# A change to a kernel

A Trainium2 kernel in raw Bass. Each change is traced through the code before it is run; then its result is given, and at the end why.

## The inputs

From the reference program:

~~~python
D_MODEL = 1024
BATCH = 1
SEQ = 256
DEPTH = 2
N_A_LAYERS = DEPTH // 2
N_B_LAYERS = DEPTH - N_A_LAYERS
Q_BLOCK = 128
NEG_INF = -1e30
NORM_EPS = 1e-6
NSA_HEADS = 16
NSA_GROUPS = 4
NSA_HPG = NSA_HEADS // NSA_GROUPS
NSA_DH = 64
CMP_BLOCK = 32
CMP_STRIDE = 16
CMP_HIDDEN = 256
SLC_BLOCK = 64
SLC_TOP = 16
WINDOW = 512
FORCE_SCORE = 1e4
NSA_IN_WIDTH = NSA_HEADS * NSA_DH + 6 * NSA_GROUPS * NSA_DH + 3 * NSA_HEADS
MLA_HEADS = 8
QK_NOPE = 128
QK_ROPE = 64
MLA_V = 128
Q_LORA = 384
KV_LORA = 256
ROPE_THETA = 10000.0
FFN_HIDDEN = -(-8 * D_MODEL // (3 * 256)) * 256
_gather_bg = jax.vmap(jax.vmap(lambda src, idx: src[idx]))
N_MIXERS = 2
D_FF = 2816
CONV_WIDTH = 31
N_HEADS = 8
HEAD_DIM = 64
QK_WIDTH = N_HEADS * 2 * HEAD_DIM
V_WIDTH = N_HEADS * 2 * HEAD_DIM
RMS_EPS = 1e-6
SUBLN_EPS = 1e-5
LN_EPS = 1e-5
N_CONV_LAYERS = (DEPTH + 1) // 2
N_ATTN_LAYERS = DEPTH // 2
_drawn_inputs = setup_inputs
def setup_inputs(seed=0):
    out = dict(first_inputs(seed))
    for name, value in second_inputs(seed + 1).items():
        if name != "x":
            out[name + "_2"] = value
    return out
def setup_inputs(seed=0):
    import zlib
    import numpy as np
    out = dict(_drawn_inputs(seed))
    spreads = {}
    factors = {'a_attn_norm': 3.271,
     'a_q_norm': 7.081,
     'a_kcmp_norm': 8.0,
     'a_kslc_norm': 8.0,
     'a_kwin_norm': 8.0,
     'a_cmp_pos_k': 8.0,
     'a_cmp_pos_v': 4.598,
     'a_cmp_k_b1': 8.0,
     'a_cmp_v_b1': 8.0,
     'kv_norm': 7.716,
     'kv_c_norm': 7.987,
     'kv_k_norm': 8.0,
     'b_attn_norm': 8.0,
     'b_q_a_norm': 8.0,
     'b_q_norm': 8.0,
     'conv_b_pw1_2': 21.299,
     'conv_ln_b_2': 22.686,
     'attn_lambda_q1_2': 30.94,
     'attn_subln_g_2': 21.968,
     'ffn_norm_pre_2': 6.706,
     'ffn_norm_post_2': 8.0,
     'mix_norm_pre_2': 4.996,
     'mix_norm_post_2': 6.871,
     'conv_b_dw_2': 8.0,
     'conv_ln_g_2': 8.0,
     'conv_b_pw2_2': 8.0,
     'attn_lambda_q2_2': 8.0,
     'attn_lambda_k2_2': 8.0}
    for name, (base, spread) in spreads.items():
        noise = np.random.default_rng([zlib.crc32(name.encode()), seed]).standard_normal(out[name].shape)
        drawn = base * np.exp(spread * noise) if base else spread * noise
        out[name] = jnp.asarray(drawn.astype(out[name].dtype))
    for name, factor in factors.items():
        out[name] = (out[name] * factor).astype(out[name].dtype)
    return out
~~~

## The kernel

This version passes the check below. Parts that the changes do not touch are left out, as marked.

~~~python
from contextlib import ExitStack
import numpy as np
import concourse.bass as bass
from concourse import mybir
ALU = mybir.AluOpType
ACT = mybir.ActivationFunctionType
F32 = mybir.dt.float32
F32R = mybir.dt.float32r
AX = mybir.AxisListType.X
P = 128
T = 256
NT = T // P
D = 1024
DC = D // P
# ... lines 15 to 17 left out
H1, G1, DH = 16, 4, 64
CMP_BLOCK, CMP_STRIDE, CMP_HIDDEN = 32, 16, 256
NCMP = (T - CMP_BLOCK) // CMP_STRIDE + 1
GJ = G1 * NCMP
IN_W = H1 * DH + 6 * G1 * DH + 3 * H1
COL_KC, COL_VC, COL_KS, COL_VS, COL_KW, COL_VW, COL_G = (H1 * DH + i * G1 * DH for i in range(7))
# ... lines 24 to 28 left out
TAPS = 31
# ... lines 30 to 35 left out
UNIT, UA = 3072, 2048
PITCH = UNIT // DC
U_IN, U_CMP, U_OUT, U_F1 = 0, 7, 10, 13
# ... lines 39 to 47 left out
CO, _at = {}, 0
for _n, _w in COLS:
    CO[_n] = _at
    _at += _w
NCOLS = _at
# ... lines 53 to 59 left out
NCONST = _at
NORM = 62
NKEEP = KO["biasc"]
# ... lines 63 to 78 left out
def projection_plan():
    plan, last, flip, eva, evd = {}, {}, 0, 0, 0
    for u in sorted(STEPS):
# ... lines 82 to 87 left out
        before = max([last.get(b, -1) for row in banks for b in row])
        added = any(b <= u < b + 3 for b in ADDED)
        eva += not added
        evd += not (added and any(u == b + 2 for b in ADDED))
        plan[u] = (banks, before, eva, evd)
        for row in banks:
# ... lines 94 to 100 stand in the diff
RD, _at = {}, 0
for _n, _w in ROUNDS:
    RD[_n] = _at
# ... lines 104 to 108 left out
NITEM = {"nsa": 2 * H1, "mla": H2, "diff": 2 * H3}
# ... lines 110 to 116 left out
def item_blocks(kind, i):
    if kind == "nsa":
        return [(b, k) for b in range(2) for k in range(i % 2 + 1)]
    if kind == "mla":
        return [(0, 0), (1, 0), (1, 1)]
    return [(0, 0), (0, 1)]
def build(nc, stream, cols_d, rows_d, wide_d, x_d, const_d, out_d, upto=10):
    ctx = ExitStack()
    with ctx:
        def sb(name, shape, dt=F32):
            return ctx.enter_context(nc.sbuf_tensor(name, shape, dt))
        def sem(name):
            return ctx.enter_context(nc.semaphore(name))
        raw = sb("raw", [P, 2, UNIT])
        whi = sb("whi", [P, 2, UNIT], F32R)
        wlo = sb("wlo", [P, 2, UNIT], F32R)
# ... lines 133 to 137 left out
        tr = sb("tr", [P, 8192])
        att = sb("att", [P, 3072])
# ... lines 140 to 142 left out
        cols = sb("cols", [P, NCOLS])
        rows = sb("rows", [P, NROWS])
        const = sb("const", [P, NKEEP])
        gates = sb("gates", [P, NT, 48])
        ss = sb("ss", [P, 64])
# ... lines 148 to 154 left out
        kcz = sb("kcz", [P, 2, GJ])
# ... lines 156 to 160 left out
        bank = [ctx.enter_context(nc.psum_tensor(f"bank{i}", [P, 512], F32)) for i in range(8)]
        acc, tp, gub = bank[0:4], bank[4:6], bank[6:8]
# ... lines 163 to 166 left out
        biasc = wide[:, :, :].rearrange("p a n -> p (a n)")[:, 0:NCONST - NKEEP]
        p1 = proj[:, 0:NT * IN_W].rearrange("p (t n) -> p t n", t=NT)
# ... lines 169 to 178 left out
        for c in range(CONV_DVE, 8):
            k = 0
            while k < TAPS:
                part = [room > 0 for room in left].index(True)
                cnt = min(TAPS - k, left[part])
                diag_runs.append((c, k, cnt, part, diag[part].shape[1] - left[part]))
                left[part] -= cnt
                k += cnt
# ... lines 187 to 198 stand in the diff
        kT2 = tr[:, 2048:4096].rearrange("p (c n) -> p c n", c=8)
        qpe = att[:, 0:1024].rearrange("p (t h n) -> p t h n", t=NT, h=H2)
        qpT = tr[:, 4096:5120].rearrange("p (c n) -> p c n", c=4)
        kpT = tr[:, 5120:6144].rearrange("p (c n) -> p c n", c=4)
# ... lines 203 to 212 left out
        s_ldx, s_ldc, s_ldk, s_ldr = sem("x_loaded"), sem("cols_loaded"), sem("const_loaded"), sem("rows_loaded")
# ... lines 214 to 218 left out
        s_loa, s_lob = sem("lo_a_done"), sem("lo_b_done")
        s_usea, s_useb = sem("piece_a_used"), sem("piece_b_used")
# ... lines 221 to 225 left out
        s_tr = sem("transposed")
        s_tf = [sem("transpose_bank_taken_0"), sem("transpose_bank_taken_1")]
        s_thi = sem("operand_hi_done")
        s_eva, s_evd = sem("step_taken_by_act"), sem("step_taken_by_dve")
# ... lines 230 to 237 left out
        ev = {name: sem(name) for name in (
            "kc2_ready", "blk_ready", "sq1_ready", "ss1_ready", "qn_ready", "kd_ready", "q1_ready", "k1_ready",
            "hx_ready", "gelu_in", "gelu_sig", "gelu_ready", "w2_done", "kcmp_sq", "kcd_ready", "kcz_ready",
            "gates_ready", "cs0", "cs1", "cm0", "cm1", "ce0", "ce1", "cp0", "cp1", "kz_zeroed", "v2_sq",
            "ckv_ready", "qa_ready", "ckv_sq", "qa_sq", "qk2_sq", "qk2_ss", "k2n_ready", "q2n_ready", "kpe_ready",
            "diagonals_ready", "conv_summed", "conv_early", "sum_ready",
# ... lines 244 to 246 left out
        plan = projection_plan()
# ... lines 248 to 250 left out
        def pw1_ready(eng, u, m, c):
            if m == 0:
                eng.wait_ge(s_pw, sum(1 for w in PW1 for mm, q in enumerate(w) if mm == 0 and q % 2 and q <= 2 * c + 1))
            elif m == 1:
                eng.wait_ge(s_usea, u + 1)
            else:
                eng.wait_ge(s_useb, u + 1)
        @block.sync
        def _(sp):
            sp.dma_start(x[:, :, :], x_d.rearrange("(t p) n -> p t n", p=P)).then_inc(s_ldx, 16)
            sp.dma_start(raw[:, 0, 0:UA], stream[0, :, 0:UA]).then_inc(s_lda[0], 16)
            sp.dma_start(cols[:, :], cols_d).then_inc(s_ldc, 16)
            sp.dma_start(const[:, :], const_d[:, 0:NKEEP]).then_inc(s_ldk, 16)
            sp.dma_start(raw[:, 0, UA:UNIT], stream[0, :, UA:UNIT]).then_inc(s_ldb[0], 16)
            sp.dma_start(raw[:, 1, 0:UA], stream[1, :, 0:UA]).then_inc(s_lda[1], 16)
            sp.dma_start(raw[:, 1, UA:UNIT], stream[1, :, UA:UNIT]).then_inc(s_ldb[1], 16)
            sp.dma_start(rows[:, :], rows_d[0].partition_broadcast(P)).then_inc(s_ldr, 16)
            sp.dma_start(biasc, const_d[:, NKEEP:NCONST]).then_inc(s_ldbc, 16)
            with sp.Fori(1, units // 2) as i:
                for j in range(2):
                    sp.wait_ge(s_loa, i * 2 + (j - 1))
                    sp.dma_start(raw[:, j, 0:UA], stream[i * 2 + j, :, 0:UA]).then_inc(s_lda[j], 16)
                    sp.wait_ge(s_lob, i * 2 + (j - 1))
                    sp.dma_start(raw[:, j, UA:UNIT], stream[i * 2 + j, :, UA:UNIT]).then_inc(s_ldb[j], 16)
            for j in range(2):
                sp.wait_ge(s_lda[j], 16 * (units // 2))
                sp.wait_ge(s_ldb[j], 16 * (units // 2))
            sp.wait_ge(s_x, 4 * upto)
            sp.dma_start(out_d.rearrange("(t p) n -> p t n", p=P), x[:, :, :]).then_inc(s_out, 16)
# ... lines 280 to 285 stand in the diff
                if n == 2:
                    pool.wait_ge(s_ldk, 16)
                    pool.wait_ge(s_ldc, 16)
# ... lines 289 to 291 left out
                    for c, k, cnt, part, at in diag_runs:
                        ins = nc.gpsimd.tensor_tensor(
                            diag[part][:, at:at + cnt, :], ident.unsqueeze(1).to_broadcast([P, cnt, P]),
                            dw[:, c, k:k + cnt].unsqueeze(2).to_broadcast([P, cnt, P]), ALU.mult)
# ... lines 296 to 301 stand in the diff
            n = dict(own=0, thi=0)
            def own(ins):
                n["own"] += 1
                ins.then_inc(s_act, 1)
                act.wait_ge(s_act, n["own"])
            def hi_a(u, i=0):
                s = u % 2
                act.wait_ge(s_lda[s], i * 16 + 16 * (u // 2 + 1))
                if u >= 2:
                    act.wait_ge(s_usea, i * 2 + (u - 1))
                nc.scalar.activation(whi[:, s, 0:UA], raw[:, s, 0:UA], ACT.Copy).then_inc(s_hia, 1)
            def hi_b(u, i=0):
                s = u % 2
                act.wait_ge(s_ldb[s], i * 16 + 16 * (u // 2 + 1))
                if u >= 2:
                    act.wait_ge(s_useb, i * 2 + (u - 1))
                nc.scalar.activation(whi[:, s, UA:UNIT], raw[:, s, UA:UNIT], ACT.Copy).then_inc(s_hib, 1)
            def step(u, dst=None, m=None, first=False):
                hi_b(u)
                hi_a(u + 1)
                if first:
                    norm(m)
                if dst is not None:
                    banks = plan[u][0]
                    act.wait_ge(s_useb, u + 1)
                    if m is not None:
                        act.wait_ge(s_rs, RSTD[f"n{m}"] + 1)
                    for j, (c, w) in enumerate(STEPS[u][2]):
                        ins = nc.scalar.activation(dst(0, u, c, w), acc[banks[0][j]][:, 0:w], ACT.Copy,
                                                   scale=1.0 if m is None else rs[:, NORM:NORM + 1])
                    ins.then_inc(s_eva, 1)
# ... lines 333 to 347 left out
            def operand(name, chunks, free):
                if free:
                    act.wait_ge(s_useb, free)
                for a in range(0, len(chunks), 2):
                    r = RD[name] + a // 2
                    act.wait_ge(s_tr, r + 1)
# ... lines 354 to 371 left out
            def post_ffn(k, f):
                for n_, q in enumerate((0, 2, 1, 3)):
                    if n_ < 3:
                        act.wait_ge(s_fin, 3 * FUNITS.index(f) + n_ + 1)
                    else:
                        act.wait_ge(s_useb, f + FC)
# ... lines 378 to 388 left out
            def attention(kind):
                base, cnt = ITEM0[kind], NITEM[kind]
                def post(i):
                    g = base + i
                    if kind == "nsa" and i % 4 == 3:
                        act.wait_ge(s_pv, g + 1)
                        nc.scalar.activation(hthi[:, i // 4, :], gub[(i // 4) % 2][:, 0:T], ACT.Copy).then_inc(s_oh, 1)
                    if kind == "mla":
                        act.wait_ge(s_pv, g + 1)
                        nc.scalar.activation(hthi[:, i, :], gub[i % 2][:, 0:T], ACT.Copy).then_inc(s_oh, 1)
                    if kind == "diff":
                        act.wait_ge(s_pv, g + 1)
                        nc.scalar.activation(diff_o[:, i % 2, (i // 2) * P:(i // 2 + 1) * P], gub[g % 2][:, 0:P],
                                             ACT.Copy).then_inc(s_od, 1)
                for i in range(cnt + 2):
                    g = base + i
                    if i < cnt:
                        act.wait_ge(s_bia, g + 1)
                        act.wait_ge(s_tr, RD[kind] + max(i - 1, 0))
# ... lines 408 to 413 left out
                    if 1 <= i <= cnt:
                        g, r = base + i - 1, RD[kind] + i - 1
                        w = P * len(item_blocks(kind, i - 1))
                        act.wait_ge(s_tr, r + 1)
                        if g >= 2:
                            act.wait_ge(s_pv, g - 1)
                        nc.scalar.activation(s_pt[:, g % 2, 0:w], tp[r % 2][:, 0:w], ACT.Copy).then_inc(s_tf[r % 2], 1)
                    if i >= 2:
                        post(i - 2)
            hi_a(0)
            act.wait_ge(s_ldc, 16)
            act.wait_ge(s_ldk, 16)
# ... lines 426 to 431 stand in the diff
                nc.scalar.activation(sq1[:, t, 0:1024], p1[:, t, 0:1024], ACT.Square)
                ins = nc.scalar.activation(
# ... lines 434 to 452 stand in the diff
                if r == 0:
                    act.wait_ge(ev["kz_zeroed"], 1)
                g0 = 2 * r
                name = "kslc_norm" if r < 2 else "kwin_norm"
                for m in range(2):
                    ins = nc.scalar.activation(
                        kz[m * 64:(m + 1) * 64, m, g0:g0 + 2, :],
                        tp[rr % 2][m * 64:(m + 1) * 64, :].rearrange("p (a n) -> p a n", a=2), ACT.Copy,
                        scale=cols[m * 64:(m + 1) * 64, CO[name]:CO[name] + 1])
                ins.then_inc(s_tf[rr % 2], 1)
# ... lines 463 to 468 stand in the diff
            r = RD["kcmp"]
            act.wait_ge(s_tr, r + 1)
            for m in range(2):
                ins = nc.scalar.activation(kcz[m * 64:(m + 1) * 64, m, :], tp[r % 2][m * 64:(m + 1) * 64, 0:GJ], ACT.Copy,
                                           scale=cols[m * 64:(m + 1) * 64, CO["kcmp_norm"]:CO["kcmp_norm"] + 1])
# ... lines 474 to 482 stand in the diff
                    nc.scalar.activation(pct[t][:, 4 * q:4 * q + 4, :],
                                         tp[r % 2][0:GJ, :].rearrange("p (h n) -> p h n", h=4), ACT.Copy)\
                        .then_inc(s_tf[r % 2], 1)
            attention("nsa")
# ... lines 487 to 497 left out
            act.wait_ge(s_evd, plan[U_KVA][3])
            act.wait_ge(s_eva, plan[U_KVA][2])
# ... lines 500 to 506 left out
            act.wait_ge(s_evd, plan[U_QA][3])
            act.wait_ge(s_eva, plan[U_QA][2])
# ... lines 509 to 518 left out
            act.wait_ge(s_evd, plan[U_QB + 1][3])
            act.wait_ge(s_eva, plan[U_QB + 1][2])
# ... lines 521 to 528 left out
            for r in range(4):
                rr = RD["k2"] + r
                act.wait_ge(s_tr, rr + 1)
                nc.scalar.activation(kT2[:, 2 * r:2 * r + 2, :], tp[rr % 2][:, :].rearrange("p (a n) -> p a n", a=2),
                                     ACT.Copy, scale=col("knope")).then_inc(s_tf[rr % 2], 1)
            for r in range(2):
                rr = RD["kpe"] + r
                act.wait_ge(s_tr, rr + 1)
                nc.scalar.activation(kpT[:, 2 * r:2 * r + 2, :], tp[rr % 2][:, :].rearrange("p (a n) -> p a n", a=2),
                                     ACT.Copy).then_inc(s_tf[rr % 2], 1)
# ... lines 539 to 631 left out
        def _(pe):
            def mm3(out, whi_, wlo_, mhi, mlo, start, stop):
                nc.tensor.matmul(out, whi_, mhi, start=start, stop=False)
                nc.tensor.matmul(out, whi_, mlo, start=False, stop=False)
                return nc.tensor.matmul(out, wlo_, mhi, start=False, stop=stop)
# ... lines 637 to 639 left out
            def rounds(name, cnt, per, blocks):
                for q in range(cnt):
                    r = RD[name] + q
                    bank_free(r)
                    for j, (rows_out, width, src) in enumerate(blocks(q)):
                        ins = nc.tensor.transpose(tp[r % 2][0:rows_out, j * per:j * per + width], src,
                                                  const[0:width, KO["ident"]:KO["ident"] + width])
                    ins.then_inc(s_tr, 1)
# ... lines 648 to 684 left out
            def step(u, k0=0, ready=None):
                kk, pitch, pieces = STEPS[u]
                s, end = u % 2, pieces[-1][0] + pieces[-1][1]
                banks, before, _, _ = plan[u]
                if before >= 0:
                    pe.wait_ge(s_eva, plan[before][2])
                    pe.wait_ge(s_evd, plan[before][3])
                pe.wait_ge(s_loa, u + 1)
                used_a = b_ready = False
                for k in range(kk):
                    if ready is not None:
                        ready(k)
                    if k * pitch + end > UA and not b_ready:
                        pe.wait_ge(s_lob, u + 1)
                        b_ready = True
                    for t in range(NT):
                        for j, (c, w) in enumerate(pieces):
                            sl = slice(k * pitch + c, k * pitch + c + w)
                            lhs = slice(t * P, (t + 1) * P)
                            ins = mm3(acc[banks[t][j]][:, 0:w], hthi[:, k0 + k, lhs], htlo[:, k0 + k, lhs],
                                      whi[:, s, sl], wlo[:, s, sl], k == 0, k == kk - 1)
                    if (k + 1) * pitch >= UA and not used_a:
                        ins.then_inc(s_usea, 1)
                        used_a = True
                ins.then_inc(s_useb, 1)
            def gate_up(f, c, i=0, ready=None):
                s, b = (f + c) % 2, c % 2
                pe.wait_ge(s_loa, i * 2 + (f + c + 1))
                for half in range(2):
                    for k in range(DC):
                        if ready is not None and half == 0:
                            ready(k)
                        at = half * 1024 + k * P
# ... lines 718 to 759 left out
            def attention(kind):
                base, cnt = ITEM0[kind], NITEM[kind]
                def scores(i):
                    g = base + i
                    if g >= 4:
                        pe.wait_ge(s_bia, g - 3)
                    b = acc[g % 4]
                    if kind == "nsa":
                        h, t = i // 2, i % 2
                        nk = P * (t + 1)
                        for br in range(2):
                            ins = nc.tensor.matmul(b[:, br * T:br * T + nk], qT[:, h // 2, t * P:(t + 1) * P],
                                                   kz[:, h % 2, br * G1 + h // 4, 0:nk], start=True, stop=True)
                    elif kind == "mla":
                        o = (i % 2) * ROPE
                        for t in range(NT):
                            nc.tensor.matmul(b[:, t * T:(t + 1) * T], qT[:, i, t * P:(t + 1) * P], kT2[:, i, :],
                                             start=True, stop=False)
                            ins = nc.tensor.matmul(b[:, t * T:(t + 1) * T], qpT[o:o + ROPE, i // 2, t * P:(t + 1) * P],
                                                   kpT[o:o + ROPE, i // 2, :], start=False, stop=True)
                    else:
                        h, t = i // 2, i % 2
                        for m in range(2):
                            ins = nc.tensor.matmul(b[:, m * T:(m + 1) * T], qT[:, h, t * P:(t + 1) * P], kz[:, m, h, :],
                                                   start=True, stop=True)
                    ins.then_inc(s_sco, 1)
                def transposes(i):
# ... lines 787 to 792 left out
                    ins.then_inc(s_tr, 1)
                def values(i):
                    g, r = base + i, RD[kind] + i
                    pe.wait_ge(s_tf[r % 2], r // 2 + 1)
                    blocks = item_blocks(kind, i)
# ... lines 798 to 814 left out
                    else:
                        h = i // 2
                        if i >= 2:
                            pe.wait_ge(s_od, i - 1)
                        for k in range(NT):
                            ins = nc.tensor.matmul(gub[g % 2][:, 0:P], pt(k), p3[:, k, 2048 + h * P:2048 + (h + 1) * P],
# ... lines 821 to 863 stand in the diff
            rounds("k1", 4, P, lambda q: [(P, P, kd[:, t, g, :, :].rearrange("p d n -> p (d n)"))
                                          for g in (2 * q, 2 * q + 1) for t in range(NT)])
            pe.wait_ge(ev["gelu_ready"], 1)
            for v in range(2):
                for half in range(2):
                    ins = nc.tensor.matmul(gub[0][0:GJ, v * DH:(v + 1) * DH], att[:, 720 + (2 * v + half) * GJ:720 + (2 * v + half + 1) * GJ],
                                           cols[:, CO["w2"] + (2 * v + half) * DH:CO["w2"] + (2 * v + half + 1) * DH],
                                           start=half == 0, stop=half == 1)
            ins.then_inc(ev["w2_done"], 1)
            pe.wait_ge(ev["kcd_ready"], 1)
# ... lines 874 to 888 stand in the diff
            pe.wait_ge(s_ol, 8)
            for u in range(U_OUT, U_OUT + 3):
                step(u)
# ... lines 892 to 931 left out
            for w, chunks in enumerate(PW1):
# ... lines 933 to 935 left out
                for m, q in enumerate(chunks):
                    if m == 2:
                        pe.wait_ge(s_lob, u + 1)
                    if q % 2 == 0 and q >= 4:
                        pe.wait_ge(s_cgu, q // 2 - 1)
                    for k in range(DC):
                        if q == 0:
                            ready(k)
                        at = m * 1024 + k * P
# ... lines 945 to 980 left out
            step(U_PW2, ready=lambda k: pe.wait_ge(ev["conv_lo"], k // 2 + 1) if k % 2 == 0 else None)
# ... lines 982 to 994 left out
            pe.wait_ge(s_eva, plan[U_QKV + 7][2])
            pe.wait_ge(s_evd, plan[U_QKV + 7][3])
# ... lines 997 to 1010 left out
        def _(dve):
            n = dict(own=0)
            V = nc.vector
            def own(ins):
                n["own"] += 1
                ins.then_inc(s_dve, 1)
                dve.wait_ge(s_dve, n["own"])
            def lo_a(u, i=0):
                s = u % 2
                dve.wait_ge(s_hia, i * 2 + (u + 1))
                V.tensor_tensor(wlo[:, s, 0:UA], raw[:, s, 0:UA], whi[:, s, 0:UA].bitcast(F32), ALU.subtract)\
                    .then_inc(s_loa, 1)
            def lo_b(u, i=0):
                s = u % 2
# ... lines 1025 to 1033 stand in the diff
                dve.wait_ge(s_useb, u + 1)
                if dst is not None:
                    for j, (c, w) in enumerate(STEPS[u][2]):
                        src = acc[banks[1][j]][:, 0:w]
                        out = dst(1, u, c, w)
                        if m is None:
                            ins = V.tensor_copy(out, src)
                        else:
                            ins = V.tensor_scalar(out, src, rs[:, NORM + 1:NORM + 2], None, ALU.mult)
                    ins.then_inc(s_evd, 1)
            def add_steps(first):
                for u in range(first, first + 3):
# ... lines 1046 to 1051 left out
                    if u < first + 2:
                        ins.then_inc(s_evd, 1)
            def rstd(name, cnt, r=P, at=0):
                dve.wait_ge(s_std, RSTD[name] + 1)
                V.reciprocal(rs[0:r, at:at + cnt], std[0:r, at:at + cnt]).then_inc(s_rs, 1)
                dve.wait_ge(s_rs, RSTD[name] + 1)
            def norm_rows(name, m):
                rstd(f"n{m}", 2, at=NORM)
                r = RD[name]
                dve.wait_ge(s_tr, r + 1)
                V.tensor_copy(rb[:, :], tp[r % 2][:, 0:T]).then_inc(s_tf[r % 2], 1)
                dve.wait_ge(s_tf[r % 2], r // 2 + 1)
            def operand(name, chunks):
                for a in range(0, len(chunks), 2):
# ... lines 1066 to 1071 left out
                    ins.then_inc(s_tf[r % 2], 1)
            both = rb[:, :].unsqueeze(1).to_broadcast([P, 2, T])
            def ffn(fi, m):
                f = FUNITS[fi]
                def chunk(j, i=0, first=False):
# ... lines 1077 to 1079 left out
                    dve.wait_ge(s_usea, i * 2 + (f + j + 1))
# ... lines 1081 to 1085 left out
                    dve.wait_ge(s_useb, i * 2 + (f + j - 1))
# ... lines 1087 to 1124 left out
            def post_mixer(k, row):
                rstd(f"post{k}", 2)
                dve.wait_ge(s_ldw[row % 2], 16 * (row // 2 + 1))
                for j in range(2):
# ... lines 1129 to 1137 left out
                    for t in range(NT):
                        V.tensor_tensor(x[:, t, sl], x[:, t, sl], xn[:, t, sl], ALU.add).then_inc(s_x, 1)
            def attention(kind):
                base, cnt = ITEM0[kind], NITEM[kind]
                def bias(i):
# ... lines 1143 to 1147 left out
                    src = acc[g % 4][:, :].rearrange("p (b n) -> p b n", b=2)[:, :, 0:nk]
# ... lines 1149 to 1158 left out
                    V.tensor_reduce(nmax[:, g % 2, 0:2], out, AX, ALU.max, negate=True).then_inc(s_bia, 1)
# ... lines 1160 to 1193 left out
                        probs(i - 1)
                    if i >= 2:
                        post(i - 2)
# ... lines 1197 to 1239 stand in the diff
            ins.then_inc(ev["qn_ready"], 1)
            for t in range(NT):
                for b in range(2):
                    c = (COL_KS, COL_KW)[b]
                    src = p1[:, t, c:c + 256].rearrange("p (g n) -> p g n", g=G1)
                    r = rs[:, 24 * t + 16 + 4 * b:24 * t + 20 + 4 * b].unsqueeze(2).to_broadcast([P, G1, DH])
# ... lines 1246 to 1260 stand in the diff
            dve.wait_ge(ev["gelu_sig"], 1)
            V.tensor_tensor(att[:, 720:960], att[:, 480:720], att[:, 0:240], ALU.mult).then_inc(ev["gelu_ready"], 1)
            rstd("kcmp", 1, GJ)
            V.tensor_copy(vcmp[:, :], gub[0][0:GJ, DH:2 * DH])
            for d in range(2):
                ins = V.tensor_scalar(kcd[:, d, :], gub[0][0:GJ, 0:DH], rs[0:GJ, 0:1], None, ALU.mult)
            ins.then_inc(ev["kcd_ready"], 1)
# ... lines 1268 to 1285 stand in the diff
                own(V.scalar_tensor_tensor(out=cst[:, 3, :], in0=cst[:, 2, :],
                                           scalar=const[:, KO["valid"] + t:KO["valid"] + t + 1],
                                           in1=gates[:, t, :].rearrange("p (h n) -> p h n", n=3)[:, :, 0],
# ... lines 1289 to 1330 left out
                ins = V.tensor_tensor(kv[:, t, :, 0:NOPE], kv[:, t, :, 0:NOPE], per_head(8 * t, NOPE), ALU.mult)
            ins.then_inc(ev["k2n_ready"], 1)
            for t in range(NT):
# ... lines 1334 to 1339 stand in the diff
            for t in range(NT):
                V.tensor_tensor(kpe[:, t, :, :], kpe[:, t, :, :], on_heads(rows[:, RO["kpe"]:RO["kpe"] + ROPE], ROPE), ALU.mult)
                ins = V.tensor_tensor(q2[:, t, :, NOPE:], q2[:, t, :, NOPE:], on_heads(rows[:, RO["qpe"]:RO["qpe"] + ROPE], ROPE), ALU.mult)
# ... lines 1343 to 1360 left out
            for r in range(4):
                rr = RD["q2"] + r
                dve.wait_ge(s_tr, rr + 1)
                V.tensor_scalar(qT[:, 2 * r:2 * r + 2, :], tp[rr % 2][:, :].rearrange("p (a n) -> p a n", a=2),
                                col("qnope"), None, ALU.mult).then_inc(s_tf[rr % 2], 1)
            for r in range(2):
                rr = RD["qpe"] + r
                dve.wait_ge(s_tr, rr + 1)
                V.tensor_copy(qpT[:, 2 * r:2 * r + 2, :], tp[rr % 2][:, :].rearrange("p (a n) -> p a n", a=2))\
                    .then_inc(s_tf[rr % 2], 1)
# ... lines 1371 to 1400 left out
            for w, chunks in enumerate(PW1):
# ... lines 1402 to 1406 left out
                for m, q in enumerate(chunks):
                    if q % 2:
# ... lines 1409 to 1416 left out
                        V.scalar_tensor_tensor(out=conv_u[:, c, PAD:PAD + T], in0=gu[:, c % 2, 0:T], scalar=col("b_pw1", c),
                                               in1=sg[:, c % 2, :], op0=ALU.add, op1=ALU.mult).then_inc(s_glu, 1)
# ... lines 1419 to 1423 left out
            for q in range(2):
                h = slice(4 * q, 4 * q + 4)
                V.tensor_tensor(conv_c[:, h, :], conv_c[:, h, :], mean, ALU.subtract).then_inc(ev["centred"], 1)
# ... lines 1427 to 1441 left out
            dve.wait_ge(s_eva, plan[U_PW2 + 2][2])
            dve.wait_ge(s_evd, plan[U_PW2 + 2][3])
            dve.wait_ge(s_ldw[1], 16)
            V.tensor_tensor(m_out, m_out, wide[:, 1, :].unsqueeze(1).to_broadcast([P, NT, D]), ALU.add).then_inc(s_wu, 1)
# ... lines 1446 to 1452 left out
                return
            operand("op_f5", [(c, col("ffn_pre", 16 + c)) for c in range(DC)])
            ffn(4, 7)
# ... lines 1456 to 1463 stand in the diff
            operand("op_qkv", [(c, col("mix_pre", 8 + c)) for c in range(DC)])
            for u in range(U_QKV, U_QKV + 8):
                step(u, lambda t, u, c, w: p3[:, t, (u - U_QKV) * PITCH + c:(u - U_QKV) * PITCH + c + w], 8, u == U_QKV)
            for r in range(4):
                rr = RD["q3"] + r
                dve.wait_ge(s_tr, rr + 1)
                V.tensor_scalar(qT[:, 2 * r:2 * r + 2, :], tp[rr % 2][:, :].rearrange("p (a n) -> p a n", a=2),
                                DH ** -0.5, None, ALU.mult).then_inc(s_tf[rr % 2], 1)
# ... lines 1472 to 1477 left out
            V.tensor_reduce(ss[:, 0:16], xflat.rearrange("p (a n) -> p a n", n=P), AX, ALU.add).then_inc(ev["sub_ss"], 1)
            rstd("subln", 16)
            ov = proj[:, 0:2048].rearrange("p (a n) -> p a n", n=P)
            V.tensor_tensor(ov, ov, rs[:, 0:16].unsqueeze(2).to_broadcast([P, 16, P]), ALU.mult).then_inc(ev["sub_ready"], 1)
# ... lines 1482 to 1484 left out
            dve.wait_ge(s_eva, plan[U_WO + 2][2])
# ... lines 1486 to 1561 left out
def shape_constants():
# ... lines 1563 to 1570 left out
    biasc = np.full((T, H1, G1, NCMP), f(-1e30))
# ... lines 1572 to 1600 left out
~~~

## The check

Each version is built for the chip and then run in the instruction-level simulator with its race detector on. The run must end, and the outputs must be finite and agree with the reference within bounds. A version can fail by a data race, a semaphore race, a deadlock, NaN or inf, wrong values, a read of memory that it has not written, or a refusal by the build. The simulator fills memory that was never written with NaN and refuses most reads of bytes that still belong to an earlier tile. The race detector takes semaphore waits and drains, with what follows from them, as order. Queue order serves between TensorE's matmuls and transposes, except in the row-tile case below; on another engine it does not order a compute instruction's write after an earlier compute instruction's read, whatever the distance. It also counts as data races, when nothing orders them, two engines on one PSUM bank and 32-partition quadrant, reads included; two matmuls from different row tiles of one tiling mode into one bank and quadrant; and two Pool instructions in which different Q7 cores both read or both write the same 16 partitions, the cores being counted from each operand's start partition. A wait on an engine's compute instruction covers its earlier compute instructions. Most reads of SBUF or PSUM bytes last written under another tensor's name are refused, padding included.

## Change 1, to the kernel above

~~~diff
--- before.py
+++ after.py
@@ -94,7 +94,7 @@
             for b in row:
                 last[b] = u
     return plan
-ROUNDS = [("op_attn", 4), ("kcvc", 2), ("q1", 4), ("k1", 4), ("kcmp", 1), ("pc0", 4), ("pc1", 4), ("nsa", 2 * H1),
+ROUNDS = [("op_attn", 4), ("kcvc", 2), ("hx", 1), ("q1", 4), ("k1", 4), ("kcmp", 1), ("pc0", 4), ("pc1", 4), ("nsa", 2 * H1),
           ("op_f1", 4), ("r_f1", 1), ("op_kv", 4), ("op_bq", 4), ("op_ckv", 1), ("op_qa", 2), ("k2", 4), ("q2", 4),
           ("kpe", 2), ("qpe", 2), ("mla", H2), ("op_f2", 4), ("r_f2", 1), ("op_f3", 4), ("r_f3", 1), ("op_conv", 4), ("r_conv", 1), ("op_f4", 4), ("r_f4", 1),
           ("op_f5", 4), ("r_f5", 1), ("op_qkv", 4), ("q3", 4), ("k3", 4), ("diff", 2 * H3), ("op_wo", 4), ("op_f6", 4), ("r_f6", 1)]
@@ -187,12 +187,15 @@
         diff_o = proj[:, 0:NT * D].rearrange("p (t n) -> p t n", t=NT)
         qT = tr[:, 0:2048].rearrange("p (c n) -> p c n", c=8)
         kz = tr[:, 2048:6144].rearrange("p (m g n) -> p m g n", m=2, g=8)
-        sq1 = tr[:, 2048:2048 + NT * 24 * 64].rearrange("p (t n) -> p t n", t=NT)
+        sq1 = att[:, 0:NT * 24 * 64].rearrange("p (t n) -> p t n", t=NT)
         blk = tr[:, 6144:6144 + 1920]
         kd = tr[:, 6144:8192].rearrange("p (t g d n) -> p t g d n", t=NT, g=8, d=2)
         pct = [xn[0:GJ, :, :].rearrange("p t n -> p (t n)").rearrange("p (h n) -> p h n", h=H1),
                tr[0:GJ, 6144:8192].rearrange("p (h n) -> p h n", h=H1)]
         kc2 = xn[:, :, :].rearrange("p t n -> p (t n)").rearrange("p (v a b n) -> p v a b n", v=2, a=2, b=2)
+        hx = att[0:GJ, 1024:1536]
+        sc_cmp = [att[:, 0:H1 * GJ], tr[:, 6144:6144 + H1 * GJ]]
+        pr_cmp = [att[:, 1024:1024 + H1 * GJ], att[:, 2048:2048 + H1 * GJ]]
         xflat = xn[:, :, :].rearrange("p t n -> p (t n)")
         blkhi = hthi[:, :, :].rearrange("p c n -> p (c n)")[:, 0:1920]
         blklo = htlo[:, :, :].rearrange("p c n -> p (c n)")[:, 0:1920]
@@ -280,6 +283,12 @@
             sp.wait_ge(s_out, 16)
         @block.gpsimd
         def _(pool):
+            def zero_halves():
+                nc.gpsimd.memset(kz[64:128, 0, :, :], 0.0)
+                return nc.gpsimd.memset(kz[0:64, 1, :, :], 0.0)
+            nc.gpsimd.memset(kcz[64:128, 0, :], 0.0)
+            nc.gpsimd.memset(kcz[0:64, 1, :], 0.0)
+            zero_halves().then_inc(ev["kz_zeroed"], 1)
             for n in range({1: 0, 2: 0, 3: 0, 4: 0, 5: 2, 6: 4, 7: 5, 8: 6, 9: 7, 10: 7}[upto]):
                 if n == 0:
                     pool.wait_ge(ev["cm1"], 1)
@@ -296,6 +305,8 @@
                     ins.then_inc(ev["diagonals_ready"], 1)
                 if n >= 2:
                     pool.wait_ge(s_wu, n - 1)
+                if n == 4:
+                    zero_halves().then_inc(ev["kz_zeroed"], 1)
                 pool.dma_start(wide[:, n % 2, :], wide_d[n].partition_broadcast(P)).then_inc(s_ldw[n % 2], 16)
         @block.scalar
         def _(act):
@@ -426,6 +437,16 @@
             operand("op_attn", [(c, col("attn_norm", c)) for c in range(DC)], 0)
             for u in range(U_IN, U_IN + 7):
                 step(u, lambda t, u, c, w: p1[:, t, (u - U_IN) * PITCH + c:(u - U_IN) * PITCH + c + w], 0, u == U_IN)
+                if u == U_IN + 4:
+                    r = RD["kcvc"] + 1
+                    act.wait_ge(s_tr, r + 1)
+                    for b in range(2):
+                        src = tp[r % 2][64 * b:64 * b + 64, :].rearrange("p (a n) -> p a n", a=2)
+                        nc.scalar.activation(kc2[0:64, 1, :, b, :], src, ACT.Copy)
+                        ins = nc.scalar.activation(kc2[64:128, 1, :, b, 0:T - 1], src[:, :, 1:T], ACT.Copy)
+                    ins.then_inc(s_tf[r % 2], 1)
+            hi_b(U_CMP)
+            hi_a(U_CMP + 1)
             act.wait_ge(s_evd, plan[U_IN + 6][3])
             act.wait_ge(s_eva, plan[U_IN + 6][2])
             for t in range(NT):
@@ -434,19 +455,22 @@
                     sq1[:, t, 1024:1536].rearrange("p (a n) -> p a n", a=2),
                     p1[:, t, COL_KS:COL_KS + 1024].rearrange("p (a n) -> p a n", a=2)[:, :, 0:256], ACT.Square)
             ins.then_inc(ev["sq1_ready"], 1)
-            nc.scalar.activation(gates[:, :, :], p1[:, :, COL_G:COL_G + 48], ACT.Sigmoid).then_inc(ev["gates_ready"], 1)
-            hi_b(U_CMP)
-            hi_a(U_CMP + 1)
+            hi_b(U_CMP + 1)
+            hi_a(U_CMP + 2)
             act.wait_ge(ev["ss1_ready"], 1)
             sqrt("qk1", 48, DH, EPS)
-            for u in (U_CMP + 1, U_CMP + 2):
-                hi_b(u)
-                hi_a(u + 1)
-            act.wait_ge(s_usea, U_CMP + 3)
+            hi_b(U_CMP + 2)
+            hi_a(U_CMP + 3)
+            for v in range(2):
+                act.wait_ge(s_usea, U_CMP + 2 + v)
+                ins = nc.scalar.activation(hx[:, v * T:(v + 1) * T], acc[2 + v][0:GJ, 0:CMP_HIDDEN], ACT.Copy)
+            ins.then_inc(ev["hx_ready"], 1)
+            r = RD["hx"]
+            act.wait_ge(s_tr, r + 1)
             for q in range(4):
-                ins = nc.scalar.activation(att[:, q * GJ:(q + 1) * GJ], acc[q][:, 0:GJ], ACT.Identity,
+                ins = nc.scalar.activation(att[:, q * GJ:(q + 1) * GJ], tp[r % 2][:, q * GJ:(q + 1) * GJ], ACT.Identity,
                                            bias=col("b1", q))
-            ins.then_inc(ev["hx_ready"], 1)
+            ins.then_inc(s_tf[r % 2], 1)
             for r in range(4):
                 rr = RD["k1"] + r
                 act.wait_ge(s_tr, rr + 1)
@@ -463,6 +487,7 @@
             act.wait_ge(ev["gelu_in"], 1)
             nc.scalar.activation(att[:, 480:720], att[:, 240:480], ACT.Sigmoid, scale=2 * 0.7978845608028654)\
                 .then_inc(ev["gelu_sig"], 1)
+            nc.scalar.activation(gates[:, :, :], p1[:, :, COL_G:COL_G + 48], ACT.Sigmoid).then_inc(ev["gates_ready"], 1)
             act.wait_ge(ev["w2_done"], 1)
             own(nc.scalar.activation(att[0:GJ, 960:1024], gub[0][0:GJ, 0:DH], ACT.Square, accum_out=ss[0:GJ, 0:1]))
             sqrt("kcmp", 1, DH, EPS)
@@ -474,9 +499,8 @@
             ins.then_inc(s_tf[r % 2], 1)
             for t in range(NT):
                 act.wait_ge(ev[f"cm{t}"], 1)
-                if t == 1:
-                    act.wait_ge(s_tr, RD["pc0"] + 4)
-                nc.scalar.activation(att[:, 1024:1024 + H1 * GJ], att[:, 0:H1 * GJ], ACT.Exp).then_inc(ev[f"ce{t}"], 1)
+                nc.scalar.activation(pr_cmp[t], sc_cmp[t], ACT.Exp).then_inc(ev[f"ce{t}"], 1)
+            for t in range(NT):
                 for q in range(4):
                     r = RD[f"pc{t}"] + q
                     act.wait_ge(s_tr, r + 1)
@@ -821,43 +845,50 @@
                                                    start=k == 0, stop=k == NT - 1)
                     ins.then_inc(s_pv, 1)
                 scores(0)
+                scores(1)
                 for i in range(cnt + 2):
-                    if i + 1 < cnt:
-                        scores(i + 1)
+                    if i + 2 < cnt:
+                        scores(i + 2)
                     if 1 <= i <= cnt:
                         transposes(i - 1)
                     if i >= 2:
                         values(i - 2)
             pe.wait_ge(s_ldk, 16)
             step(U_IN, ready=x_operand("op_attn", 0))
-            for u in range(U_IN + 1, U_IN + 7):
+            for u in range(U_IN + 1, U_IN + 5):
                 step(u)
-            pe.wait_ge(s_eva, 7)
-            pe.wait_ge(s_evd, 7)
+            pe.wait_ge(s_eva, plan[U_IN + 3][2])
+            pe.wait_ge(s_evd, plan[U_IN + 3][3])
             rounds("kcvc", 2, P, lambda q: [(P, P, p1[:, t, COL_KC + q * T + a * P:COL_KC + q * T + (a + 1) * P])
                                             for a in range(2) for t in range(NT)])
-            pe.wait_ge(ev["blk_ready"], 1)
+            step(U_IN + 5)
+            step(U_IN + 6)
+            pe.wait_ge(s_eva, 6)
+            pe.wait_ge(s_evd, 6)
             for w in range(3):
                 u = U_CMP + w
                 s = u % 2
                 for m in range(12 if w < 2 else 8):
+                    e = 12 * w + m
+                    v = e // 16
                     if m == 0:
                         pe.wait_ge(s_loa, u + 1)
-                    if m == 8:
+                    if m == 8 or e == 30:
                         pe.wait_ge(s_lob, u + 1)
-                    e = 12 * w + m
-                    for half in range(2):
-                        at = m * CMP_HIDDEN + half * P
-                        mv = slice(e * GJ, (e + 1) * GJ)
-                        ins = mm3(acc[(e // 16) * 2 + half][:, 0:GJ], whi[:, s, at:at + P], wlo[:, s, at:at + P],
-                                  blkhi[:, mv], blklo[:, mv], e % 16 == 0, e % 16 == 15)
-                        if w == 2 and m == 7 and half == 0:
-                            pe.wait_ge(s_lob, u + 1)
-                            ins.then_inc(s_useb, 1)
+                    if e % 16 == 0:
+                        pe.wait_ge(ev["blk_ready"], v + 1)
+                    mv = slice(e * GJ, (e + 1) * GJ)
+                    at = slice(m * CMP_HIDDEN, (m + 1) * CMP_HIDDEN)
+                    ins = mm3(acc[2 + v][0:GJ, 0:CMP_HIDDEN], blkhi[:, mv], blklo[:, mv], whi[:, s, at], wlo[:, s, at],
+                              e % 16 == 0, e % 16 == 15)
+                    if e == 30:
+                        ins.then_inc(s_useb, 1)
                     if m == 7:
                         ins.then_inc(s_usea, 1)
                 if w < 2:
                     ins.then_inc(s_useb, 1)
+            pe.wait_ge(ev["hx_ready"], 1)
+            rounds("hx", 1, GJ, lambda q: [(P, GJ, hx[:, j * P:(j + 1) * P]) for j in range(4)])
             pe.wait_ge(ev["qn_ready"], 1)
             rounds("q1", 4, P, lambda q: [(P, P, p1[:, t, c * P:(c + 1) * P]) for c in (2 * q, 2 * q + 1) for t in range(NT)])
             pe.wait_ge(ev["kd_ready"], 1)
@@ -874,15 +905,13 @@
             rounds("kcmp", 1, P, lambda q: [(P, GJ, kcd[:, :, :].rearrange("p d n -> p (d n)"))])
             taken("kcmp", 1)
             for t in range(NT):
-                if t == 1:
-                    pe.wait_ge(ev["cm0"], 1)
                 for h in range(H1):
-                    ins = nc.tensor.matmul(acc[2 + h // 8][:, (h % 8) * GJ:(h % 8 + 1) * GJ], qT[:, h // 2, t * P:(t + 1) * P],
+                    ins = nc.tensor.matmul(acc[2 - 2 * t + h // 8][:, (h % 8) * GJ:(h % 8 + 1) * GJ], qT[:, h // 2, t * P:(t + 1) * P],
                                            kcz[:, h % 2, :], start=True, stop=True)
                 ins.then_inc(ev[f"cs{t}"], 1)
             for t in range(NT):
                 pe.wait_ge(ev[f"cp{t}"], 1)
-                rounds(f"pc{t}", 4, P, lambda q: [(GJ, P, att[:, 1024 + (4 * q + j) * GJ:1024 + (4 * q + j + 1) * GJ])
+                rounds(f"pc{t}", 4, P, lambda q: [(GJ, P, pr_cmp[t][:, (4 * q + j) * GJ:(4 * q + j + 1) * GJ])
                                                   for j in range(4)])
             taken("pc1", 4)
             attention("nsa")
@@ -1025,9 +1054,11 @@
                 dve.wait_ge(s_hib, i * 2 + (u + 1))
                 V.tensor_tensor(wlo[:, s, UA:UNIT], raw[:, s, UA:UNIT], whi[:, s, UA:UNIT].bitcast(F32), ALU.subtract)\
                     .then_inc(s_lob, 1)
-            def step(u, dst=None, m=None, first=False):
+            def step(u, dst=None, m=None, first=False, between=None):
                 lo_b(u)
                 lo_a(u + 1)
+                if between is not None:
+                    between()
                 if first:
                     rstd(f"n{m}", 2, at=NORM)
                 banks = plan[u][0]
@@ -1197,43 +1228,46 @@
             lo_a(0)
             dve.wait_ge(s_ldc, 16)
             dve.wait_ge(s_ldk, 16)
-            dve.wait_ge(s_ldr, 16)
             operand("op_attn", [(c, col("attn_norm", c)) for c in range(DC)])
+            def blocks():
+                dve.wait_ge(s_tf[(RD["kcvc"] + 1) % 2], (RD["kcvc"] + 1) // 2 + 1)
+                for v in range(2):
+                    for half in range(2):
+                        src = kc2[:, v, :, :, :].rearrange("p a b n -> p (a b) n").rearrange("p g (j c r) -> p g j c r", c=8, r=2)
+                        src = src[:, :, half:half + NCMP, :, 0].rearrange("p g j c -> p c g j")
+                        at = (v * 16 + half * 8) * GJ
+                        pos = cols[:, CO["pos"] + v * 16 + half * 8:CO["pos"] + v * 16 + half * 8 + 8]
+                        ins = V.tensor_tensor(blk[:, at:at + 8 * GJ].rearrange("p (c g j) -> p c g j", c=8, g=G1), src,
+                                              pos.unsqueeze(2).unsqueeze(3).to_broadcast([P, 8, G1, NCMP]), ALU.add)
+                own(ins)
             for u in range(U_IN, U_IN + 7):
-                step(u, lambda t, u, c, w: p1[:, t, (u - U_IN) * PITCH + c:(u - U_IN) * PITCH + c + w], 0, u == U_IN)
+                step(u, lambda t, u, c, w: p1[:, t, (u - U_IN) * PITCH + c:(u - U_IN) * PITCH + c + w], 0, u == U_IN,
+                     blocks if u == U_IN + 5 else None)
+                if u == U_IN + 4:
+                    r = RD["kcvc"]
+                    dve.wait_ge(s_tr, r + 1)
+                    for b in range(2):
+                        src = tp[r % 2][64 * b:64 * b + 64, :].rearrange("p (a n) -> p a n", a=2)
+                        V.tensor_copy(kc2[0:64, 0, :, b, :], src)
+                        ins = V.tensor_copy(kc2[64:128, 0, :, b, 0:T - 1], src[:, :, 1:T])
+                    ins.then_inc(s_tf[r % 2], 1)
+                    dve.wait_ge(s_tf[r % 2], r // 2 + 1)
             for v in range(2):
-                r = RD["kcvc"] + v
-                dve.wait_ge(s_tr, r + 1)
-                for b in range(2):
-                    src = tp[r % 2][64 * b:64 * b + 64, :].rearrange("p (a n) -> p a n", a=2)
-                    V.tensor_copy(kc2[0:64, v, :, b, :], src)
-                    ins = V.tensor_copy(kc2[64:128, v, :, b, 0:T - 1], src[:, :, 1:T])
-                ins.then_inc(s_tf[r % 2], 1)
-                dve.wait_ge(s_tf[r % 2], r // 2 + 1)
-            for v in range(2):
-                for half in range(2):
-                    src = kc2[:, v, :, :, :].rearrange("p a b n -> p (a b) n").rearrange("p g (j c r) -> p g j c r", c=8, r=2)
-                    src = src[:, :, half:half + NCMP, :, 0].rearrange("p g j c -> p c g j")
-                    at = (v * 16 + half * 8) * GJ
-                    pos = cols[:, CO["pos"] + v * 16 + half * 8:CO["pos"] + v * 16 + half * 8 + 8]
-                    for c in range(8):
-                        ins = V.tensor_scalar(blk[:, at + c * GJ:at + (c + 1) * GJ].rearrange("p (g j) -> p g j", g=G1),
-                                              src[:, c, :, :], pos[:, c:c + 1], None, ALU.add)
-            own(ins)
-            own(V.tensor_copy(blkhi, blk))
-            V.tensor_tensor(blklo, blk, blkhi.bitcast(F32), ALU.subtract).then_inc(ev["blk_ready"], 1)
-            lo_b(U_CMP)
+                h = slice(v * 16 * GJ, (v + 1) * 16 * GJ)
+                own(V.tensor_copy(blkhi[:, h], blk[:, h]))
+                V.tensor_tensor(blklo[:, h], blk[:, h], blkhi[:, h].bitcast(F32), ALU.subtract).then_inc(ev["blk_ready"], 1)
+                if v == 0:
+                    lo_b(U_CMP)
             lo_a(U_CMP + 1)
+            lo_b(U_CMP + 1)
+            lo_a(U_CMP + 2)
             dve.wait_ge(ev["sq1_ready"], 1)
-            V.tensor_reduce(ss[:, 0:48], tr[:, 2048:2048 + 3072].rearrange("p (a n) -> p a n", n=DH), AX, ALU.add)\
+            V.tensor_reduce(ss[:, 0:48], att[:, 0:3072].rearrange("p (a n) -> p a n", n=DH), AX, ALU.add)\
                 .then_inc(ev["ss1_ready"], 1)
             dve.wait_ge(ev["ss1_ready"], 1)
-            V.memset(kz[64:128, 0, :, :], 0.0)
-            V.memset(kz[0:64, 1, :, :], 0.0).then_inc(ev["kz_zeroed"], 1)
-            V.memset(kcz[64:128, 0, :], 0.0)
-            V.memset(kcz[0:64, 1, :], 0.0)
+            lo_b(U_CMP + 2)
             rstd("qk1", 48)
-            dve.wait_ge(ev["blk_ready"], 1)
+            dve.wait_ge(ev["blk_ready"], 2)
             for t in range(NT):
                 qv = p1[:, t, 0:1024].rearrange("p (h n) -> p h n", h=H1)
                 ins = V.tensor_tensor(qv, qv, rs[:, 24 * t:24 * t + 16].unsqueeze(2).to_broadcast([P, H1, DH]), ALU.mult)
@@ -1246,15 +1280,14 @@
                     for d in range(2):
                         ins = V.tensor_tensor(kd[:, t, 4 * b:4 * b + 4, d, :], src, r, ALU.mult)
             ins.then_inc(ev["kd_ready"], 1)
-            for u in (U_CMP + 1, U_CMP + 2):
-                lo_b(u)
-                lo_a(u + 1)
+            lo_a(U_CMP + 3)
             for r in range(4):
                 rr = RD["q1"] + r
                 dve.wait_ge(s_tr, rr + 1)
                 V.tensor_scalar(qT[:, 2 * r:2 * r + 2, :], tp[rr % 2][:, :].rearrange("p (a n) -> p a n", a=2),
                                 col("q_norm"), DH ** -0.5, ALU.mult, ALU.mult).then_inc(s_tf[rr % 2], 1)
-            dve.wait_ge(ev["hx_ready"], 1)
+            r = RD["hx"]
+            dve.wait_ge(s_tf[r % 2], r // 2 + 1)
             own(V.tensor_tensor(att[:, 240:480], att[:, 0:240], att[:, 0:240], ALU.mult))
             own(V.tensor_scalar(att[:, 240:480], att[:, 240:480], 0.044715, 1.0, ALU.mult, ALU.add))
             V.tensor_tensor(att[:, 240:480], att[:, 240:480], att[:, 0:240], ALU.mult).then_inc(ev["gelu_in"], 1)
@@ -1268,18 +1301,19 @@
             dve.wait_ge(ev["gates_ready"], 1)
             dve.wait_ge(s_ldbc, 16)
             for t in range(NT):
-                sc = att[:, 0:H1 * GJ]
-                pc = att[:, 1024:1024 + H1 * GJ]
                 dve.wait_ge(ev[f"cs{t}"], 1)
                 for b in range(2):
                     w = 8 * GJ
                     k = (2 * t + b) * w
-                    ins = V.tensor_tensor(sc[:, b * w:(b + 1) * w], biasc[:, k:k + w], acc[2 + b][:, 0:w], ALU.add)
+                    ins = V.tensor_tensor(sc_cmp[t][:, b * w:(b + 1) * w], biasc[:, k:k + w], acc[2 - 2 * t + b][:, 0:w], ALU.add)
                 own(ins)
-                sv, pv = sc.rearrange("p (h n) -> p h n", h=H1), pc.rearrange("p (h n) -> p h n", h=H1)
+                sv = sc_cmp[t].rearrange("p (h n) -> p h n", h=H1)
                 own(V.tensor_reduce(cst[:, 0, :], sv, AX, ALU.max))
                 V.tensor_tensor(sv, sv, cst[:, 0, :].unsqueeze(2).to_broadcast([P, H1, GJ]), ALU.subtract)\
                     .then_inc(ev[f"cm{t}"], 1)
+                dve.wait_ge(ev[f"cm{t}"], 1)
+            for t in range(NT):
+                pv = pr_cmp[t].rearrange("p (h n) -> p h n", h=H1)
                 dve.wait_ge(ev[f"ce{t}"], 1)
                 own(V.tensor_reduce(cst[:, 1, :], pv, AX, ALU.add))
                 own(V.reciprocal(cst[:, 2, :], cst[:, 1, :]))
@@ -1334,6 +1368,7 @@
                 ins = V.tensor_tensor(q2[:, t, :, :], q2[:, t, :, :], per_head(16 + 8 * t, QK), ALU.mult)
             ins.then_inc(ev["q2n_ready"], 1)
             dve.wait_ge(ev["q2n_ready"], 1)
+            dve.wait_ge(s_ldr, 16)
             for t in range(NT):
                 ins = V.tensor_tensor(kpe[:, t, :, :], on_heads(kva[:, t, KVL:KVL + ROPE], ROPE), per_head(8 * t, ROPE), ALU.mult)
             own(ins)
@@ -1456,8 +1491,6 @@
             post_ffn(3, 4)
             if upto <= 8:
                 return
-            V.memset(kz[64:128, 0, :, :], 0.0)
-            V.memset(kz[0:64, 1, :, :], 0.0).then_inc(ev["kz_zeroed"], 1)
             lv = rows[:, RO["lambda"]:RO["lambda"] + 256].rearrange("p (a b n) -> p a b n", a=2, b=2)
             own(V.tensor_tensor(lamt[:, :].rearrange("p (a n) -> p a n", a=2), lv[:, :, 0, :], lv[:, :, 1, :], ALU.mult))
             V.tensor_reduce(lam[:, 0:2], lamt[:, :].rearrange("p (a n) -> p a n", a=2), AX, ALU.add).then_inc(ev["lam_sum"], 1)
~~~

### Trace

1. Hunks in order.
- ROUNDS: "hx" inserted at round 6; every later round changes bank parity.
- Views: `sq1` moves from tr to att 0:3072; `hx` is att[0:60, 1024:1536]; `sc_cmp` is att 0:960 and tr 6144:7104; `pr_cmp` is att 1024:1984 and 2048:3008.
- Pool: zeroes kcz and kz at the start, and kz again at n == 4.
- ACT: takes kcvc round 1; hi_b/hi_a calls reordered; evacuates hx; gates sigmoid later; both Exps come before the pct copies.
- PE: scores two items ahead; kcvc between steps 4 and 5; compression swaps operands into acc[2+v]; cs1 goes to acc[0..1].
- DVE: `blocks` inside step 5; blk_ready counts to 2; lo calls reordered; score and softmax loops split; the s_ldr wait moves later; memsets removed.

2. Rounds. op_attn 0-3, kcvc 4-5, hx 6, q1 7-10, k1 11-14, kcmp 15, pc0 16-19, pc1 20-23, nsa from 24. Printed users index by RD, `r % 2` and `r // 2 + 1`. Can increments of s_tf[0] by ACT (round 6) and DVE (4, 8) mix? PE frees the bank before each round, so round 8 needs round 6 taken. DVE's hx wait, s_tf[0] >= 4, follows q1 and names rounds 0, 2, 4, 6. The body of bank_free is left out; its use is unchanged.

3. kcvc. PE waits for eva and evd of step 3, both 4: columns 0:1536 of p1 are written, and rounds read 1024:1536. ACT waits s_tr >= 6 and writes kc2 v=1 from tp[1]; DVE waits s_tr >= 5 and writes v=0 from tp[0]. Different banks. `blocks` waits s_tf[1] >= 3, which is rounds 1, 3, 5, so v=1 has landed. DVE's own half is covered by its s_tf[0] wait.

4. `blocks` operands. in0 has three free dims [8, 4, 15] with steps 2, 256, 16; out is contiguous; in1 is broadcast over two. Legal? The Trainium skill's page on VectorE operands gives the tensor_tensor layout as three 3-D patterns, and the SBUF page keeps partitions apart from the step/count pairs. It fits. Even indices up to 254 are read, so element 255 of the upper half, which the copies do not write, is not touched. Order e = 16v + 8half + c matches the old layout.

5. blk split. hthi/htlo are overwritten after DVE's step 6 waited s_useb >= 7, so all projection reads are over. v=0 gives blk_ready 1, v=1 gives 2. PE asks 1 at e=0 and 2 at e=16. kd overwrites blk only after blk_ready >= 2.

6. Compression on PE. Stationary blk [128, 60], moving weight [128, 256], output [60, 256]: 1 KiB of a bank. Three products remain hi·hi, hi·lo, lo·hi. acc[2], acc[3] were last used by step 5 if pairs alternate (one 384-wide piece, two row halves); waits of 6 match step 5. The flip lines are left out. Trip w=0: e 0..11, usea 8 at m=7. w=1: e 12..23, group 0 ends at e=15, usea 9 at e=19. w=2: e 24..31, useb 10 at e=30, usea 10 at e=31. ACT reads acc[2] after 9 and acc[3] after 10, each complete.

7. Cycle among hi, lo and PE? ACT: hi_b(7) needs useb 6; hi_a(8) usea 7; sq1; hi_b(8) useb 7; hi_a(9) usea 8, which PE reaches with loa 8 and blk_ready 1. DVE then does lo_b(7), lo_a(8), lo_b(8), lo_a(9), all supplied, and ss1. ACT sqrt, hi_b(9) needs useb 8 (lob 8 given), hi_a(10) needs usea 9. DVE lo_b(9) gives lob 10, which PE asks at e=30. lo_a(10) comes after kd. No cycle.

8. hx. ACT writes att[0:60, 1024:1536] after ss1_ready, so the reduce over sq1 is done. Transpose j = 2v + half lands at tp[:, 60j:60j+60] with a 60-wide identity, matching b1's column q. ACT then writes att 0:240; DVE reads it behind step 2's wait. All 128 rows are written.

9. Softmax. cs0 uses acc[2..3] after hx_ready; cs1 uses acc[0..1], whose last readers precede qn_ready via sq1's waits. sc_cmp[1] covers kd, read by k1 transposes before cs1. cst[:, 0] is rewritten at t=1 only after the new cm0 wait. Does losing the pc0 wait before Exp 1 expose cst[:, 3]? At t=1 the own() on the sum covers DVE's earlier t=0 instructions before cst[:, 3] is written; the tail is left out. pct[1] overwrites sc_cmp[1] after ce1, cp1 and s_tr. biasc is read for both t before cm1, which gates the wide DMA.

10. Pool zeroing. Who reads the halves? ACT waits kz_zeroed at k1, and its later s_tf and kcz copies carry the order to PE; kcz memsets precede the increment. Different Q7 cores: memsets from partitions 64 and 0 each use cores 0-3 on different partitions. Against the 128-partition diag product the cores differ, but cm1 lies between the first pair and diag. At n == 4, s_wu >= 3 comes through DVE, after the PE has used the diagonals. Could norm scratch or conv/FFN buffers lie in tr 2048:6144 while Pool writes? Those views are left out; no printed line puts one there. sq1, the visible conflict, has been moved.

11. Look-ahead. scores(i+2) waits s_bia >= g-3, so bias(g-4) has read acc[g%4]. For i=1 it needs no wait (g=3), and taken("pc1") covers acc[3]. At i=4, g=6 needs bias 2, which DVE reaches with values up to PE's earlier trips. Last: i=29 issues g=31, needing s_bia 28. It closes for mla (base 32) alike.

12. rows. The s_ldr wait now precedes the kpe block; the first printed row reads (kpe, qpe) follow it. Lines 1289 to 1330 are left out. The gates sigmoid reads columns nobody rewrites, and gates_ready still precedes DVE's use.

13. Weighing. Nothing printed fails. The riskiest new access is Pool's kz memset outside DVE's order, at start and at n == 4; `act.wait_ge(ev["kz_zeroed"], 1)` and `pool.wait_ge(s_wu, n - 1)` close it as far as shown, with a data race on a hidden tr view as the remaining possibility. The forecast is a pass.

Verdict before the run: it passes the check (chance of passing: 75 in 100).

### Result

The version passed the check.

## Why change 1 passed

A near version failed with a data race:

~~~text
PsumBankConflict: PSUM bank conflict (core 0): PE WRITE(bank0) and the earlier Activation READ(bank0) both use PSUM bank 0, partitions 0-31, and nothing orders them: the earlier instruction is Activation instruction #37 and engine PE is only synchronized with Activation instructions through #36.
Prior Instruction I-199 : ACT Activation wait:S[rstd_done]>=1 out=[dt.float32@proj_set+2304:[[7168, 128], [1, 304]]] in=[dt.float32@bank0_set:[[512, 128], [1, 304]], 0, dt.float32@rs_set+62:[[64, 128], [1, 1]], 0] func=ActivationFunctionType.Copy  update:S[step_taken_by_act]++1
[cut]
~~~

From that version to this one (the hunks that bear on the fault; 3 others are left out):

~~~diff
--- before.py
+++ after.py
@@ -454,15 +456,13 @@
                     p1[:, t, COL_KS:COL_KS + 1024].rearrange("p (a n) -> p a n", a=2)[:, :, 0:256], ACT.Square)
             ins.then_inc(ev["sq1_ready"], 1)
-            nc.scalar.activation(gates[:, :, :], p1[:, :, COL_G:COL_G + 48], ACT.Sigmoid).then_inc(ev["gates_ready"], 1)
-            hi_b(U_CMP)
-            hi_a(U_CMP + 1)
+            hi_b(U_CMP + 1)
+            hi_a(U_CMP + 2)
             act.wait_ge(ev["ss1_ready"], 1)
             sqrt("qk1", 48, DH, EPS)
-            for u in (U_CMP + 1, U_CMP + 2):
-                hi_b(u)
-                hi_a(u + 1)
+            hi_b(U_CMP + 2)
+            hi_a(U_CMP + 3)
             for v in range(2):
                 act.wait_ge(s_usea, U_CMP + 2 + v)
-                ins = nc.scalar.activation(hx[:, v * T:(v + 1) * T], acc[v][0:GJ, 0:CMP_HIDDEN], ACT.Copy)
+                ins = nc.scalar.activation(hx[:, v * T:(v + 1) * T], acc[2 + v][0:GJ, 0:CMP_HIDDEN], ACT.Copy)
             ins.then_inc(ev["hx_ready"], 1)
             r = RD["hx"]
@@ -879,5 +880,5 @@
                     mv = slice(e * GJ, (e + 1) * GJ)
                     at = slice(m * CMP_HIDDEN, (m + 1) * CMP_HIDDEN)
-                    ins = mm3(acc[v][0:GJ, 0:CMP_HIDDEN], blkhi[:, mv], blklo[:, mv], whi[:, s, at], wlo[:, s, at],
+                    ins = mm3(acc[2 + v][0:GJ, 0:CMP_HIDDEN], blkhi[:, mv], blklo[:, mv], whi[:, s, at], wlo[:, s, at],
                               e % 16 == 0, e % 16 == 15)
                     if e == 30:
~~~

The place that could most easily have broken is the first compression write. PE waits `pe.wait_ge(s_eva, 6)` and `pe.wait_ge(s_evd, 6)`, which says that steps 0 to 5 have been taken, not step 6.

The near version wrote `acc[v]`, so its first group went to bank 0. Its message names the open reader: an Activation copy of 304 columns out of bank 0 to `proj_set+2304`. With `PITCH` 384 and `IN_W` 2608, that is step 6 (6 × 384 = 2304, 2608 − 2304 = 304). It raises `step_taken_by_act` to 7, and PE had asked for 6. The message agrees: the reader is #37 and PE is synchronized only through #36.

This version writes `acc[2 + v][0:GJ, 0:CMP_HIDDEN]` and reads `acc[2 + v]` on ACT. If steps alternate bank pairs, banks 2 and 3 last belonged to step 5, which the waits of 6 cover. The message fixes bank 0 for step 6; the lines that choose the pairs are left out.

Banks 0 and 1 are used again at `acc[2 - 2 * t + h // 8]` for t = 1. By then step 6 is taken: ACT waits for both counts before `sq1_ready`, and PE waits for `qn_ready`, which follows it.

The rule comes from the message and the check, and the Trainium skill's PSUM page agrees: engines must be ordered per bank and quadrant.

On a chip. No chip run of this version is shown, and a pass in the simulator leaves that open.

The trace in hindsight. The forecast was right. Step 6 decided it: banks 2 and 3 with waits of 6 that match step 5. It rested on a left-out choice of bank pairs ("if pairs alternate"); the near version's message supports it by putting step 6 in bank 0. Step 9 closed the later use of banks 0 and 1.

Step 13 named Pool's `kz` memset as the riskiest access, while the near run shows how thin the bank choice was. The result settles, for the simulator only, the doubts over left-out lines: the hidden views of `tr` against the early and late memsets, and `s_wu` against the diagonals (step 10), the tail of the softmax loop (step 9), and earlier reads of `rows` (step 12).

To carry over. When new PE work is placed straight after a step with a wait that covers only the step before it, list which PSUM banks each of the two steps uses and check that the new output does not go to the pair that the wait has not freed.
